# Reordering of the MLP up-projection: early block products taken in pairs, right-hand sums split into two stages, scratch ring resized

A Trainium2 kernel in Tile, reviewed for correctness before it was run.

## The reference

~~~python
import jax, jax.numpy as jnp
from jax import lax
import numpy as np
D_MODEL = 1024
BATCH = 1
SEQ = 1024
DEPTH = 2
N_MIXERS = 2
N_MLA = (DEPTH + 1) // 2
N_HGRN = DEPTH // 2
MLA_HEADS = 8
MLA_Q_LORA = 512
MLA_KV_LORA = 256
MLA_NOPE = 128
MLA_ROPE = 64
MLA_V = 128
ROPE_BASE = 10000.0
ATTN_BLOCK = 128
HGRN_HEADS = 8
HGRN_DK = D_MODEL // HGRN_HEADS
HGRN_DV = D_MODEL // HGRN_HEADS
HGRN_CHUNK = 32
D_FF = 4 * D_MODEL
EPS = 1e-6
kernel_name = "hybrid_mla_hgrn2_sqrelu_sandwich"
def rms_norm(x, g):
    xf = x.astype(jnp.float32)
    y = xf * lax.rsqrt(jnp.mean(xf * xf, axis=-1, keepdims=True) + EPS)
    return (y * g.astype(jnp.float32)).astype(x.dtype)
def rope_cos_sin(positions):
    inv_freq = jnp.power(ROPE_BASE, -jnp.arange(0, MLA_ROPE, 2, dtype=jnp.float32) / MLA_ROPE)
    ang = positions.astype(jnp.float32)[..., None] * inv_freq
    return jnp.cos(ang), jnp.sin(ang)
def apply_rope(t, cos, sin):
    tf = t.astype(jnp.float32)
    t1, t2 = jnp.split(tf, 2, axis=-1)
    return jnp.concatenate([t1 * cos - t2 * sin, t1 * sin + t2 * cos], axis=-1).astype(t.dtype)
def mla_mixer(h, cos, sin, w_in, q_norm, kv_norm, w_uq, w_ukv, w_o):
    B, S, _ = h.shape
    H = MLA_HEADS
    proj = h @ w_in
    c_q, c_kv, k_r = jnp.split(proj, [MLA_Q_LORA, MLA_Q_LORA + MLA_KV_LORA], axis=-1)
    q = (rms_norm(c_q, q_norm) @ w_uq).reshape(B, S, H, MLA_NOPE + MLA_ROPE)
    q_nope = q[..., :MLA_NOPE]
    q_rope = apply_rope(q[..., MLA_NOPE:], cos[:, :, None, :], sin[:, :, None, :])
    kv = (rms_norm(c_kv, kv_norm) @ w_ukv).reshape(B, S, H, MLA_NOPE + MLA_V)
    k_nope, v = kv[..., :MLA_NOPE], kv[..., MLA_NOPE:]
    k_rope = apply_rope(k_r, cos, sin)
    scale = (MLA_NOPE + MLA_ROPE) ** -0.5
    nb = S // ATTN_BLOCK
    qn_b = q_nope.reshape(B, nb, ATTN_BLOCK, H, MLA_NOPE).transpose(1, 0, 2, 3, 4)
    qr_b = q_rope.reshape(B, nb, ATTN_BLOCK, H, MLA_ROPE).transpose(1, 0, 2, 3, 4)
    k_pos = jnp.arange(S)
    def block(args):
        qn, qr, blk = args
        s = (jnp.einsum('bqhd,bkhd->bhqk', qn, k_nope)
             + jnp.einsum('bqhr,bkr->bhqk', qr, k_rope)).astype(jnp.float32) * scale
        q_pos = blk * ATTN_BLOCK + jnp.arange(ATTN_BLOCK)
        s = jnp.where(q_pos[:, None] >= k_pos[None, :], s, -jnp.inf)
        p = jax.nn.softmax(s, axis=-1).astype(v.dtype)
        return jnp.einsum('bhqk,bkhd->bqhd', p, v)
    o = lax.map(block, (qn_b, qr_b, jnp.arange(nb)))
    o = o.transpose(1, 0, 2, 3, 4).reshape(B, S, H * MLA_V)
    return o @ w_o
def hgrn2_mixer(h, lb, w_in, o_norm, w_o):
    B, S, _ = h.shape
    H, DK, DV, C = HGRN_HEADS, HGRN_DK, HGRN_DV, HGRN_CHUNK
    nc = S // C
    HK, HV = H * DK, H * DV
    proj = h @ w_in
    q_x, f_x, i_x, g_x = jnp.split(proj, [HK, 2 * HK, 2 * HK + HV], axis=-1)
    def heads(t, d):
        return t.astype(jnp.float32).reshape(B, nc, C, H, d).transpose(0, 3, 1, 2, 4)
    f = lb + (1.0 - lb) * jax.nn.sigmoid(f_x.astype(jnp.float32))
    q = heads(jax.nn.silu(q_x.astype(jnp.float32)), DK)
    k = heads(1.0 - f, DK)
    log_f = heads(jnp.log(f), DK)
    v = heads(i_x, DV)
    b = jnp.cumsum(log_f, axis=3)
    b_ref = b[:, :, :, C // 2:C // 2 + 1, :]
    b_last = b[:, :, :, -1:, :]
    q_rel = q * jnp.exp(b - b_ref)
    k_rel = k * jnp.exp(b_ref - b)
    causal = jnp.tril(jnp.ones((C, C), dtype=bool))
    a = jnp.where(causal, jnp.einsum('bhncd,bhnsd->bhncs', q_rel, k_rel), 0.0)
    o_intra = jnp.einsum('bhncs,bhnse->bhnce', a, v)
    q_dec = q * jnp.exp(b)
    k_dec = k * jnp.exp(b_last - b)
    chunk_decay = jnp.exp(b_last[:, :, :, 0, :])
    def step(state, xs):
        qd, kd, vc, dec = xs
        o_inter = jnp.einsum('bhcd,bhde->bhce', qd, state)
        state = dec[..., None] * state + jnp.einsum('bhcd,bhce->bhde', kd, vc)
        return state, o_inter
    mv = lambda t: jnp.moveaxis(t, 2, 0)
    s0 = jnp.zeros((B, H, DK, DV), jnp.float32)
    _, o_inter = lax.scan(step, s0, (mv(q_dec), mv(k_dec), mv(v), mv(chunk_decay)))
    o = o_intra + jnp.moveaxis(o_inter, 0, 2)
    o = o.transpose(0, 2, 3, 1, 4).reshape(B, S, H, DV)
    gate = jax.nn.silu(g_x.astype(jnp.float32)).reshape(B, S, H, DV)
    o = rms_norm(o, o_norm) * gate
    return o.reshape(B, S, HV).astype(h.dtype) @ w_o
def sq_relu_mlp(h, w1, w2):
    a = jax.nn.relu(h @ w1)
    return (a * a) @ w2
def setup_inputs(seed: int = 0) -> dict:
    key = jax.random.key(seed)
    ks = jax.random.split(key, 16)
    f32 = jnp.float32
    nrm = lambda k, shape, fan_in: jax.random.normal(k, shape, f32) * (fan_in ** -0.5)
    mla_in_w = MLA_Q_LORA + MLA_KV_LORA + MLA_ROPE
    hgrn_in_w = 3 * HGRN_HEADS * HGRN_DK + HGRN_HEADS * HGRN_DV
    return {
        "x": jax.random.normal(ks[0], (BATCH, SEQ, D_MODEL), f32),
        "positions": jnp.broadcast_to(jnp.arange(SEQ, dtype=jnp.int32), (BATCH, SEQ)),
        "norm_gains": 1.0 + 0.1 * jax.random.normal(ks[1], (DEPTH, 4, D_MODEL), f32),
        "mla_w_in": nrm(ks[2], (N_MLA, D_MODEL, mla_in_w), D_MODEL),
        "mla_q_norm": 1.0 + 0.1 * jax.random.normal(ks[3], (N_MLA, MLA_Q_LORA), f32),
        "mla_kv_norm": 1.0 + 0.1 * jax.random.normal(ks[4], (N_MLA, MLA_KV_LORA), f32),
        "mla_w_uq": nrm(ks[5], (N_MLA, MLA_Q_LORA, MLA_HEADS * (MLA_NOPE + MLA_ROPE)), MLA_Q_LORA),
        "mla_w_ukv": nrm(ks[6], (N_MLA, MLA_KV_LORA, MLA_HEADS * (MLA_NOPE + MLA_V)), MLA_KV_LORA),
        "mla_w_o": nrm(ks[7], (N_MLA, MLA_HEADS * MLA_V, D_MODEL), MLA_HEADS * MLA_V),
        "hgrn_w_in": nrm(ks[8], (N_HGRN, D_MODEL, hgrn_in_w), D_MODEL),
        "hgrn_lb_logits": 0.1 * jax.random.normal(ks[9], (DEPTH, HGRN_HEADS * HGRN_DK), f32),
        "hgrn_o_norm": 1.0 + 0.1 * jax.random.normal(ks[10], (N_HGRN, HGRN_DV), f32),
        "hgrn_w_o": nrm(ks[11], (N_HGRN, HGRN_HEADS * HGRN_DV, D_MODEL), HGRN_HEADS * HGRN_DV),
        "mlp_w1": nrm(ks[12], (DEPTH, D_MODEL, D_FF), D_MODEL),
        "mlp_w2": nrm(ks[13], (DEPTH, D_FF, D_MODEL), D_FF),
    }
def reference(x, positions, norm_gains, mla_w_in, mla_q_norm, mla_kv_norm, mla_w_uq, mla_w_ukv,
              mla_w_o, hgrn_w_in, hgrn_lb_logits, hgrn_o_norm, hgrn_w_o, mlp_w1, mlp_w2):
    cos, sin = rope_cos_sin(positions)
    p = jax.nn.softmax(hgrn_lb_logits.astype(jnp.float32), axis=0)
    lower_bounds = jnp.cumsum(p, axis=0) - p[0]
    h = x
    for layer in range(DEPTH):
        slot = layer // N_MIXERS
        a = rms_norm(h, norm_gains[layer, 0])
        if layer % N_MIXERS == 0:
            m = mla_mixer(a, cos, sin, mla_w_in[slot], mla_q_norm[slot], mla_kv_norm[slot],
                          mla_w_uq[slot], mla_w_ukv[slot], mla_w_o[slot])
        else:
            m = hgrn2_mixer(a, lower_bounds[layer], hgrn_w_in[slot], hgrn_o_norm[slot], hgrn_w_o[slot])
        h = h + rms_norm(m, norm_gains[layer, 1])
        a = rms_norm(h, norm_gains[layer, 2])
        h = h + rms_norm(sq_relu_mlp(a, mlp_w1[layer], mlp_w2[layer]), norm_gains[layer, 3])
    return h
_drawn_inputs = setup_inputs
def setup_inputs(seed=0):
    import zlib
    import numpy as np
    out = dict(_drawn_inputs(seed))
    spreads = {}
    factors = {'hgrn_lb_logits': 8.0}
    for name, (base, spread) in spreads.items():
        noise = np.random.default_rng([zlib.crc32(name.encode()), seed]).standard_normal(out[name].shape)
        drawn = base * np.exp(spread * noise) if base else spread * noise
        out[name] = __import__('jax').numpy.asarray(drawn.astype(out[name].dtype))
    for name, factor in factors.items():
        out[name] = (out[name] * factor).astype(out[name].dtype)
    return out
~~~

## The kernel before

This version passed the check below.

Parts that the change does not touch are left out, as marked.

~~~python
import math
from contextlib import ExitStack
import numpy as np
import concourse.bass as bass
import concourse.tile as tile
from concourse import mybir
from concourse._compat import with_exitstack
from concourse.masks import make_identity
F32 = mybir.dt.float32
F32R = mybir.dt.float32r
BF16 = mybir.dt.bfloat16
I32 = mybir.dt.int32
AF = mybir.ActivationFunctionType
ALU = mybir.AluOpType
AX = mybir.AxisListType
PSUM = bass.MemoryType.PSUM
DRAM = bass.MemoryType.DRAM
P = 128
S = 1024
D = 1024
NT = S // P
KT = D // P
H = 8
QL = 512
KVL = 256
NOPE = 128
ROPE = 64
VD = 128
FF = 4096
CH = 32
EPS = 1e-6
NEG = -1.0e30
ROPE_BASE = 10000.0
LAG = (150, 100, 250)
AHEAD = (150, 150)
EARLY = 8
SCALE = (NOPE + ROPE) ** -0.5
# ... lines 38 to 48 left out
def trunk(ctx, tc, x, x_t, positions, norm_gains, mla_w_in, mla_q_norm, mla_kv_norm, mla_w_uq, mla_w_ukv, mla_w_o,
          hgrn_w_in, hgrn_lb_logits, hgrn_o_norm, hgrn_w_o, mlp_w1, mlp_w2, out):
    nc = tc.nc
    PE, ACT, DVE, POOL, SP = nc.tensor, nc.scalar, nc.vector, nc.gpsimd, nc.sync
    def pool(stack, name, bufs=1, side=None, **kw):
        return stack.enter_context(tc.tile_pool(name=name, bufs=bufs, side=side, reuse_waits="tile", **kw))
    uid = [0]
    def new(p, shape, dt, tag, bufs=None):
        uid[0] += 1
        kw = {} if bufs is None else {"bufs": bufs}
        return p.tile(shape, dt, tag=tag, name=f"{tag}_{uid[0]}", **kw)
    def split(dst, src):
        ACT.activation(dst[:, 0], src, AF.Copy)
        DVE.tensor_tensor(dst[:, 1], src, dst[:, 0].bitcast(F32), ALU.subtract)
    def mm3(ps, lhs, rhs, start, stop, more=False):
        PE.matmul(ps, lhs[0], rhs[0], start=start, stop=False, skip_group_check=more)
        PE.matmul(ps, lhs[0], rhs[1], start=False, stop=False, skip_group_check=more)
# ... lines 66 to 69 left out
    dram = ctx.enter_context(tc.tile_pool(name="scratch", bufs=1, space=DRAM))
# ... lines 71 to 82 left out
    PG = pool(ctx, "pg", 2, space=PSUM)
# ... lines 84 to 101 left out
    def meansq(src, junk, out=None):
        s = small("ssq", 8, 8)[:, :1] if out is None else out
        ACT.activation(junk, src, AF.Square, scale=D ** -0.5, accum_out=s)
        return s
    def rstd_from(ms, more=None):
        r = small("rstd", 8, 8)[:, :1]
        if more is None:
            DVE.tensor_scalar(r, ms, EPS, None, ALU.add)
        else:
            DVE.scalar_tensor_tensor(r, ms, EPS, more, ALU.add, ALU.add)
        POOL.tensor_tensor(r, r, nhalf[:, :1], ALU.pow)
        return r
# ... lines 114 to 117 left out
    def cols_to_parts(wp, dst, row, n, dt=F32):
        k = n // P
        t = new(wp, [8, P], dt, f"ctp{dt}")
        SP.dma_start(t[:k], row.rearrange("(k p) -> k p", p=P))
        if dt is not F32:
            t2 = new(wp, [8, P], F32, "ctpf")
            DVE.tensor_copy(t2[:k], t[:k])
# ... lines 125 to 128 left out
    def split_scaled(dst, src, c):
        ACT.activation(dst[:, 0], src, AF.Copy, scale=c)
        DVE.scalar_tensor_tensor(dst[:, 1], src, c, dst[:, 0].bitcast(F32), ALU.mult, ALU.subtract)
    def into_features(xn, A, t, whole=False):
        for g in range(2):
            ps = new(PG, [P, 512], F32, "tr")
            for j in range(4):
                k = 4 * g + j
                PE.transpose(ps[:, j * P:(j + 1) * P], xn[:, k * P:(k + 1) * P], ident)
            if whole and (g, t // 4) == (0, 1):
                ACT.activation(A["whole"][:, t % 4], ps.rearrange("p (k q) -> p k q", q=P), AF.Copy)
            else:
                at = A[g, t // 4][:, :, :, (t % 4) * P:(t % 4 + 1) * P]
                split(at, ps.rearrange("p (k q) -> p k q", q=P))
    def token_scales(wp, xt, t):
        r = new(wp, [P, 1], F32, f"r{t}")
# ... lines 145 to 147 left out
        return r
    def finish_rows(wp, y, ms, gpost, gpre, src, dst, t, xt_bufs=2, xt=None, part=slice(0, D)):
        rows = slice(t * P, (t + 1) * P)
        if xt is None:
            xt = new(wp, [P, D], F32, "xt", xt_bufs)
            tc.keep_in_program_order(SP.dma_start(xt, src[rows, :]))
        if ms is None:
            ms = [meansq(y[:, n * 512:(n + 1) * 512], new(wp, [P, 512], BF16, "junk")) for n in range(2)]
        r = rstd_from(*ms)
        DVE.tensor_tensor(y[:, part], y[:, part], gpost[:, part], ALU.mult)
        DVE.scalar_tensor_tensor(xt, y, r, xt, ALU.mult, ALU.add)
        POOL.dma_start(dst[rows, :], xt)
        if gpre is not None:
            r = rstd_from(meansq(xt, y))
            DVE.scalar_tensor_tensor(y, xt, r, gpre, ALU.mult, ALU.mult)
    def finish(wp, y, ms, gpost, gpre, src, dst, A, t, lag, whole=False, xt_bufs=2):
        finish_rows(wp, y, ms, gpost, gpre, src, dst, t, xt_bufs)
        with tc.high_priority(offset=-lag):
            into_features(y, A, t, whole)
    lb = new(const, [P, H], F32, "lb")
    lb1 = new(const, [P, H], F32, "lb1")
    on = new(const, [P, 1], F32, "on")
    m1 = new(const, [P, P], I32, "m1")
    def hgrn_consts(wp):
# ... lines 172 to 182 left out
        DVE.tensor_tensor(mxl, l0, l1, ALU.max)
        POOL.tensor_tensor(l0, l0, mxl, ALU.subtract)
        POOL.tensor_tensor(l1, l1, mxl, ALU.subtract)
        ACT.activation(l0, l0, AF.Exp)
        ACT.activation(l1, l1, AF.Exp)
# ... lines 188 to 191 left out
        POOL.tensor_tensor(l1, l0, l1, ALU.add)
        POOL.tensor_tensor(lb, l1, l0, ALU.subtract)
        POOL.tensor_scalar(lb1, lb, -1.0, 1.0, ALU.mult, ALU.add)
    def mla():
        left, right = ExitStack(), ExitStack()
        R0 = pool(right, "mla_r0", side="right")
        ckvT = new(R0, [P, 2, 2, S], F32R, "ckvT")
        rs = ExitStack()
        gq = new(R0, [P, 4], F32, "gq")
        gkv = new(R0, [P, 2], F32, "gkv")
        R1 = own["sbuf"] = pool(rs, "mla_r1", side="right")
        cqT = new(R1, [P, 2, 4, S], F32R, "cqT")
        krt = new(R1, [P, NT, 2 * ROPE], F32, "krt")
        cos = new(R1, [P, NT, 32], F32, "cos")
        sin = new(R1, [P, NT, 32], F32, "sin")
        def wunit(src, n, gain=None, raw=None):
            if raw is None:
                raw = raw_tile()
            else:
# ... lines 211 to 219 left out
            w = w_tile()
            if gain is None:
                split(w[:, :, :n], raw[:, :n])
            else:
                m = n // gain.shape[-1]
# ... lines 225 to 227 left out
        ps0 = ExitStack()
        own["psum"] = pool(ps0, "p0mm", 4, space=PSUM)
        l0 = ExitStack()
        W0 = pool(l0, "mla_w0", side="left")
        A = new(W0, [P, 2, KT, S], F32R, "A")
        win = mla_w_in[0].rearrange("(k p) c -> p k c", p=P)
# ... lines 234 to 240 left out
        def tokens_in(t):
            for k in kparts(t):
                split(A[:, :, k, t * P:(t + 1) * P], xf[t][:, k])
        def load_x(t):
            xt = new(W0, [P, D], F32, "xt", 2)
# ... lines 246 to 266 left out
        def kv_out(t, ps):
# ... lines 268 to 272 left out
            for j in range(2):
                PE.transpose(pt[:, j * P:(j + 1) * P], cn[:, j * P:(j + 1) * P], ident)
            split(ckvT[:, :, :, t * P:(t + 1) * P], pt[:, :KVL].rearrange("p (k q) -> p k q", q=P))
        def q_out(t, ps):
            cn = new(W0, [P, 512], F32, "cn", 3)
# ... lines 278 to 280 left out
            for j in range(4):
                PE.transpose(pt[:, j * P:(j + 1) * P], cn[:, j * P:(j + 1) * P], ident)
            split(cqT[:, :, :, t * P:(t + 1) * P], pt.rearrange("p (k q) -> p k q", q=P))
        wkv = [wcols(QL, KVL + ROPE, 0)]
        xf = {0: load_xt(0)}
# ... lines 286 to 293 left out
        T = pool(tb, "tables", side="right")
# ... lines 295 to 327 left out
        DVE.tensor_scalar(kh, kh, 2.0 ** 11, None, ALU.mult)
        DVE.tensor_tensor(kl, kf, kh, ALU.subtract)
        parts, rest = two_pi_parts()
        for p_ in parts:
            DVE.scalar_tensor_tensor(angf, kh, -p_, angf, ALU.mult, ALU.add)
            DVE.scalar_tensor_tensor(angf, kl, -p_, angf, ALU.mult, ALU.add)
        DVE.scalar_tensor_tensor(angf, kf, -rest, angf, ALU.mult, ALU.add)
        lim = 3.1415925
        DVE.tensor_scalar(angf, angf, lim, -lim, ALU.min, ALU.max)
# ... lines 337 to 346 left out
        for d in range(2):
            POOL.tensor_tensor(kd[:, :, d, 0], kc[:, :, 0], ks[:, :, 1], ALU.subtract)
            POOL.tensor_tensor(kd[:, :, d, 1], ks[:, :, 0], kc[:, :, 1], ALU.add)
        wq = [wcols(0, QL, i) for i in range(4)]
# ... lines 351 to 353 left out
        for t in range(NT):
            q_out(t, proj_tile(t, wq, QL))
        tb.close()
        l0.close()
        Q = pool(left, "mla_q", side="left")
        q = new(Q, [P, 2, H, S], F32R, "q")
        lq = ExitStack()
        Q2 = pool(lq, "mla_qr", side="left")
        qrt = new(Q2, [P, NT, 512], F32, "qrt")
        krS = new(Q2, [P, S], F32R, "krS")
# ... lines 364 to 367 left out
        l1 = ExitStack()
        W1 = pool(l1, "mla_w1", side="left")
        wuq = mla_w_uq[0].rearrange("(k p) (h c) -> p k h c", p=P, c=NOPE + ROPE)
        wr = [wunit(wuq[:, 2 * i:2 * i + 2, :, NOPE:], 1024, gq[:, 2 * i:2 * i + 2]) for i in range(2)]
        for t in range(NT):
# ... lines 373 to 385 left out
            o = qrt[:, t, :].rearrange("p (h a b) -> p h a b", a=2, b=32)
            POOL.tensor_tensor(o[:, :, 0], a[:, :, 0], b[:, :, 1], ALU.subtract)
            POOL.tensor_tensor(o[:, :, 1], b[:, :, 0], a[:, :, 1], ALU.add)
        for n in range(2):
# ... lines 390 to 393 left out
            ACT.activation(krS[:, c], pt, AF.Copy)
            DVE.tensor_tensor(krL[:, c], pt, krS[:, c].bitcast(F32), ALU.subtract)
        for h in range(H):
            w = wunit(wuq[:, :, h, :NOPE], 512, gq)
            for n in range(2):
# ... lines 399 to 402 left out
                split_scaled(q[:, :, h, n * 512:(n + 1) * 512], ps, SCALE)
        l1.close()
        rs.close()
        ps0.close()
        ps1 = ExitStack()
        psc = pool(ps1, "psc", 2, space=PSUM)
        ra = ExitStack()
        R2 = pool(ra, "mla_att", side="right")
        wukv = mla_w_ukv[0].rearrange("(k p) c -> p k c", p=P)
        wkvs, kTs, qSs, vch = {}, {}, {}, {}
# ... lines 413 to 418 left out
        def keys(h, n):
# ... lines 420 to 423 left out
            for k in range(2):
                c0 = k * 512 + (h % 2) * 256
                mm3(ps, (wkv[:, 0, c0:c0 + NOPE], wkv[:, 1, c0:c0 + NOPE]),
                    (ckvT[:, 0, k, n * 512:(n + 1) * 512], ckvT[:, 1, k, n * 512:(n + 1) * 512]), k == 0, k == 1)
            split(kTs[h][:, :, n * 512:(n + 1) * 512], ps)
        def qrope(h):
            qd = new(R2, [P, NT, 2, ROPE], F32R, "qd")
            src = qrt[:, :, h * ROPE:(h + 1) * ROPE]
            ACT.activation(qd[:, :, 0], src, AF.Copy, scale=SCALE)
            DVE.scalar_tensor_tensor(qd[:, :, 1], src, SCALE, qd[:, :, 0].bitcast(F32), ALU.mult, ALU.subtract)
            qS = qSs[h] = new(R2, [P, S], F32R, "qS", 2)
            for n in range(2):
# ... lines 436 to 439 left out
        def values(hp, cch):
# ... lines 441 to 450 left out
            v = vch[hp, cch] = new(R2, [P, 2, 512], F32R, "v", 6)
            split(v, ps)
        def scores(h, j):
            pts = []
            kT, qS = kTs[h], qSs[h]
            for i in (2 * j, 2 * j + 1):
                L = (i + 1) * P
# ... lines 458 to 479 left out
        def attend(h, j, pts):
            po = new(PG, [P, 512], F32, "mm")
            for c in range(j + 1):
# ... lines 483 to 489 left out
                pT = new(R2, [P, 2, 512], F32R, "pT", 5)
                split(pT[:, :, :n], pt[:, :n])
                v = vch[h // 2, c]
                for kk in range(2):
                    vc = slice(kk * 256 + (h % 2) * P, kk * 256 + (h % 2 + 1) * P)
                    lo = 0 if c < j or kk == 0 else P
                    cc = slice(kk * 256, kk * 256 + 256 - lo)
                    mm3(po[:, lo:256], (v[:, 0, vc], v[:, 1, vc]), (pT[:, 0, cc], pT[:, 1, cc]),
                        c == 0 and kk == 0, c == j and kk == 1)
            split(q[:, :, h, j * 256:(j + 1) * 256], po[:, :256])
        load_w(0)
        keys(0, 0)
# ... lines 502 to 506 left out
        for si, (h, j) in enumerate(steps):
# ... lines 508 to 526 left out
            pend = nxt
        ra.close()
        lq.close()
        right.close()
        ps1.close()
        return q, left
    q, qstack = mla()
    G = own["sbuf"] = pool(ctx, "global", side="right")
    def wunit(src, shape):
# ... lines 536 to 538 left out
        w = w_tile()
        split(w, raw)
        return w
    PM = own["psum"] = pool(ctx, "pmm", 2, space=PSUM)
    own.update(n=4, m=3, k=4)
    for _ in range(2):
        new(G, [P, 1024], F32, "raw")
        new(G, [P, 2, 1024], F32R, "w", 4)
        new(G, [P, 512], F32, "he", 2)
    act = {}
    def open_A(mlp_only=False):
        act["stack"] = ExitStack()
        p = pool(act["stack"], "acts", side="right")
        A = act["A"] = {}
        for g in range(2):
            for th in range(2):
                if (g, th) != (0, 1) or not mlp_only:
                    A[g, th] = new(p, [P, 2, KT // 2, 512], F32R, f"A{g}{th}")
        if mlp_only:
            act["whole"] = ExitStack()
            A["whole"] = new(pool(act["whole"], "whole", side="right"), [P, 4, KT // 2, P], F32, "whole")
    def close_A():
        act.pop("stack").close()
        act.pop("A")
    with qstack:
        with tc.tile_pool(name="mla_wo", bufs=1, side="left", reuse_waits="tile") as wp:
            wv = mla_w_o[0].rearrange("(k p) c -> p k c", p=P)
            ms0 = new(wp, [P, NT], F32, "ms0")
            for n in range(2):
                ws = [wunit(wv[:, 2 * i:2 * i + 2, n * 512:(n + 1) * 512], (2, 512)) for i in range(4)]
                if n == 0:
                    open_A(True)
                    gpost = row_bcast(wp, "gpost", norm_gains[0, 1], D)
                    gpre = row_bcast(wp, "gpre", norm_gains[0, 2], D)
                for t in range(NT):
                    ps = bank()
                    for h in range(H):
                        w = ws[h // 2]
                        c = slice((h % 2) * 512, (h % 2 + 1) * 512)
                        tk = slice(t * P, (t + 1) * P)
                        mm3(ps, (q[:, 0, h, tk], q[:, 1, h, tk]), (w[:, 0, c], w[:, 1, c]), h == 0, h == H - 1)
                    y = new(wp, [P, D], F32, "y", 3)
                    if n == 0:
                        meansq(ps, y[:, :512], ms0[:, t:t + 1])
                        ACT.activation(y[:, :512], ps, AF.Copy)
                        SP.dma_start(ysp[t * P:(t + 1) * P, :], y[:, :512])
                    else:
                        SP.dma_start(y[:, :512], ysp[t * P:(t + 1) * P, :])
                        ms1 = meansq(ps, y[:, 512:])
                        ACT.activation(y[:, 512:], ps, AF.Copy)
                        finish(wp, y, (ms1, ms0[:, t:t + 1]), gpost, gpre, x, res[0], act["A"], t, LAG[0], True, 3)
    NP = FF // 256
    hsp = new(dram, [7, NP * P, 512], F32, "hsp")
    psp = new(dram, [EARLY * P, 512], F32, "psp")
    def mlp_up(layer):
        A = act["A"]
        w1 = mlp_w1[layer].rearrange("(k p) c -> p k c", p=P)
        with tc.tile_pool(name=f"up{layer}", bufs=1, side="left", reuse_waits="tile") as wp:
            NH, NM = (7, 4) if layer == 0 else (4, 8)
            new(wp, [P, 512], F32, "h", NH)
            new(wp, [P, 1024], F32, "s", 3)
            T2 = new(wp, [P, 2, 4, 512], F32R, "T2")
            T3 = new(wp, [P, 2, 4, 512], F32R, "T3")
            T4 = new(wp, [P, 2, 4, 512], F32R, "T4")
            new(wp, [P, 1024], F32, "raw")
            B11, B12, B21, B22 = A[0, 0], A["whole"], A[1, 0], A[1, 1]
            T1 = A[0, 1] if (0, 1) in A else new(wp, [P, 2, 4, 512], F32R, "T1")
            def f32(x):
                return x.bitcast(F32)
            def tsums():
                for k in range(0, 4, 2):
                    def part(X, i):
                        return f32(X[:, i, k:k + 2])
                    def tmp():
                        return new(wp, [P, 1024], F32, "s", 3).rearrange("p (k c) -> p k c", c=512)
                    a, b, c = tmp(), tmp(), tmp()
                    b12 = B12[:, :, k:k + 2].rearrange("p t k q -> p k t q")
                    def by_tile(x):
                        return x.rearrange("p k (t q) -> p k t q", q=P)
                    DVE.tensor_tensor(by_tile(b), b12, by_tile(part(B11, 0)), ALU.subtract)
                    DVE.tensor_tensor(b, b, part(B11, 1), ALU.subtract)
                    d = c
                    DVE.tensor_tensor(d, part(B22, 0), b, ALU.subtract)
                    DVE.tensor_tensor(d, d, part(B22, 1), ALU.add)
                    split(T2[:, :, k:k + 2], d)
                    DVE.tensor_tensor(by_tile(a), by_tile(part(B22, 0)), b12, ALU.subtract)
                    DVE.tensor_tensor(a, a, part(B22, 1), ALU.add)
                    split(T1[:, :, k:k + 2], b)
                    split(T3[:, :, k:k + 2], a)
                    e = d
                    DVE.tensor_tensor(e, part(B21, 0), d, ALU.subtract)
                    DVE.tensor_tensor(e, e, part(B21, 1), ALU.add)
                    split(T4[:, :, k:k + 2], e)
            def product(ps, w, X, more=False):
                for k in range(4):
                    mm3(ps, (w[:, 0, k], w[:, 1, k]), (X[:, 0, k], X[:, 1, k]), not more and k == 0, k == 3, more)
            hs = {"n": 0, "more": None, "r": 0}
            ring = ["he"] * 2 + ["h"] * NH + ["h2"] * NM
            def h512():
                tag = ring[hs["n"] % len(ring)]
                hs["n"] += 1
                p, bufs = {"he": (G, 2), "h": (wp, NH), "h2": (hs["more"], NM)}[tag]
                return new(p, [P, 512], F32, tag, bufs)
            def raw_early(p):
                own["n"] += 1
                r = new(G0 if own["n"] % 2 else G, [P, 1024], F32, "raw").rearrange("p (k c) -> p k c", c=P)
                SP.dma_start(r, w1[:, :, p * 256:p * 256 + P])
                return r
            def raw_half(p, kh):
                hs["r"] += 1
                r = new((wp, G0, G)[hs["r"] % 3], [P, 1024], F32, "raw").rearrange("p (k c) -> p k c", c=256)
                SP.dma_start(r, w1[:, kh * 4:(kh + 1) * 4, p * 256:(p + 1) * 256])
                return r
            def w_parts(src):
                own["w"] = own.get("w", 0) + 1
                w = new(G0, [P, 2, 1024], F32R, "w", 1) if own["w"] % 5 == 0 else new(G, [P, 2, 1024], F32R, "w", 4)
                n = src.shape[1] * src.shape[2]
                v = w[:, :, :n].rearrange("p i (k c) -> p i k c", c=src.shape[2])
                split(v, src)
                return v
            def spill(i, p, h):
                POOL.dma_start(hsp[i, p * P:(p + 1) * P, :], h)
            def act2(h, src):
                ACT.activation(h, src, AF.Relu)
                ACT.activation(h, h, AF.Square)
            def first_two(p, wa):
                a = new(PG, [P, 512], F32, "mm")
                product(a, wa, B11)
                sP1 = h512() if p >= EARLY else new(G, [P, 512], F32, "he", 2)
                ACT.activation(sP1, a, AF.Copy)
                return a, sP1
            def add_second(p, a, w12):
                product(a, w12[:, :, :, :P], B21, True)
                h11 = h512() if p >= EARLY else new(G, [P, 512], F32, "he", 2)
                act2(h11, a)
                spill(0, p, h11)
                return h11
            def others(p, rA, rB, wb, sP1, h11, second=None):
                s12 = new(wp, [P, 1024], F32, "s", 3).rearrange("p (k c) -> p k c", c=256)
                s34 = new(wp, [P, 1024], F32, "s", 3).rearrange("p (k c) -> p k c", c=256)
                DVE.tensor_tensor(s12[:, :, :P], rA[:, :, P:], rB[:, :, P:], ALU.add)
                DVE.tensor_tensor(s12[:, :, P:], s12[:, :, :P], rA[:, :, :P], ALU.subtract)
                wS12 = w_parts(s12)
                DVE.tensor_tensor(s34[:, :, :P], rA[:, :, :P], rA[:, :, P:], ALU.subtract)
                DVE.tensor_tensor(s34[:, :, P:], rB[:, :, :P], s12[:, :, P:], ALU.subtract)
                b = new(PG, [P, 512], F32, "tr")
                product(b, wS12[:, :, :, P:], T2)
                U = h512()
                DVE.tensor_tensor(U, b, sP1, ALU.add)
                if second is not None:
                    h11 = second()
                wS34 = w_parts(s34)
                c = new(PM, [P, 512], F32, "mm")
                product(c, wS12[:, :, :, :P], T1)
                X5 = h512()
                DVE.tensor_tensor(X5, c, U, ALU.add)
                d = new(PM, [P, 512], F32, "c")
                product(d, wS34[:, :, :, :P], T3)
                h22 = h512()
                DVE.tensor_tensor(h22, d, X5, ALU.add)
                product(c, wS34[:, :, :, P:], B22, True)
                h12 = X5
                DVE.tensor_tensor(h12, c, U, ALU.add)
                product(d, wb, T4, True)
                h21 = U
                DVE.tensor_tensor(h21, d, U, ALU.add)
                for h in (h22, h12, h21):
                    act2(h, h)
                spill(3, p, h22)
                s1 = h512()
                DVE.tensor_tensor(s1, h12, h22, ALU.add)
                spill(4, p, s1)
                s2 = h512()
                DVE.tensor_tensor(s2, s1, h11, ALU.subtract)
                spill(5, p, s2)
                s3 = h12
                DVE.tensor_tensor(s3, h11, h12, ALU.subtract)
                spill(6, p, s3)
                spill(1, p, h21)
                s4 = h512()
                DVE.tensor_tensor(s4, h21, s2, ALU.subtract)
                spill(2, p, s4)
            for p in range(EARLY):
                with tc.high_priority(offset=AHEAD[layer]):
                    w12 = w_parts(raw_early(p))
                    a, sP1 = first_two(p, w12[:, :, :4])
                    POOL.dma_start(psp[p * P:(p + 1) * P, :], sP1)
                    add_second(p, a, w12[:, :, 4:])
            tsums()
            act["whole"].close()
            hs["more"] = pool(act["stack"], f"more{layer}", side="right")
            for p in range(NP):
                rA, rB = raw_half(p, 0), raw_half(p, 1)
                if p < EARLY:
                    h11 = h512()
                    SP.dma_start(h11, hsp[0, p * P:(p + 1) * P, :])
                    sP1 = h512()
                    SP.dma_start(sP1, psp[p * P:(p + 1) * P, :])
                    others(p, rA, rB, w_parts(rB[:, :, P:]), sP1, h11)
                else:
                    a, sP1 = first_two(p, w_parts(rA[:, :, :P]))
                    wb = w_parts(rB)
                    others(p, rA, rB, wb[:, :, :, P:], sP1, None, lambda: add_second(p, a, wb))
    def mlp_down(layer, src, dst, gpre_row):
        w2 = mlp_w2[layer].rearrange("(q g p) c -> p g q c", g=2, p=P)
        with tc.tile_pool(name=f"down{layer}", bufs=1, side="left", reuse_waits="tile") as wp:
            sr = ExitStack()
            wr = pool(sr, f"downr{layer}", side="right")
            NC = 2
            KC = NP // NC
            own["s"] = 0
            def piece(tag, p, bufs, k, n):
                t = new(p, [P, 2, 512], F32, tag, bufs)
                tc.keep_in_program_order(SP.dma_start(t, w2[:, k, n[0]:n[0] + 2, n[1] * 512:(n[1] + 1) * 512]))
                return t
            def passing():
                own["n"] += 1
                own["s"] += 1
                return (new(G0 if own["n"] % 2 else G, [P, 1024], F32, "raw") if own["s"] % 3 or own["s"] < 5 else
                        new(wr, [P, 1024], F32, "sx", 1)).rearrange("p (k c) -> p k c", c=512)
            def sparts(i, q):
                r = passing()
                SP.dma_start(r, hsp[i].rearrange("(q p) c -> p q c", p=P)[:, q:q + 2, :])
                return parts(r)
            def parts(src, own_tile=False):
                own["w"] = own.get("w", 0) + 1
                if own_tile:
                    w = new(wr, [P, 2, 1024], F32R, "wx", 4)
                elif own["w"] % 5 == 0:
                    w = new(G0, [P, 2, 1024], F32R, "w", 1)
                else:
                    w = new(G, [P, 2, 1024], F32R, "w", 4)
                v = w.rearrange("p i (k c) -> p i k c", c=512)
                split(v, src)
                return v
            for c in range(NC):
                last = c == NC - 1
                qs = [c * KC + 2 * i for i in range(KC // 2)]
                s11, s21, s22 = {}, {}, {}
                def first11(q):
                    r = passing()
                    SP.dma_start(r, w2[:, 0, q:q + 2, :512])
                    return r
                def load11(q):
# ... lines 783 to 787 left out
                def load12(q):
                    return piece("s12", wr, 3, 0, (q, 1))
                def t1(q):
                    b12 = load12(q)
                    load11(q)
                    tc.keep_in_program_order(DVE.tensor_tensor(s11[q], b12, s11[q], ALU.subtract))
                    return s11[q]
                def load22(q):
                    s22[q] = piece("s22", wr, KC // 2, 1, (q, 1))
                    return s22[q]
                def sums(q):
                    tc.keep_in_program_order(DVE.tensor_tensor(s11[q], s22[q], s11[q], ALU.subtract))
                    tc.keep_in_program_order(DVE.tensor_tensor(s21[q], s21[q], s11[q], ALU.subtract))
                def t3(q):
                    b12 = load12(q)
                    tc.keep_in_program_order(DVE.tensor_tensor(s22[q], s22[q], b12, ALU.subtract))
                def factors(i, q, right, own_tile=False):
                    wS = sparts(i, q)
                    return wS, parts(right(q), own_tile)
                def two(bank, tt, wS, wT, kk, first, end, more):
                    tk = slice(tt * P, (tt + 1) * P)
                    mm3(bank, (wS[:, 0, kk, tk], wS[:, 1, kk, tk]), (wT[:, 0, kk], wT[:, 1, kk]), first, end, more)
                def product(i, banks, right, more=False, after=None, n1=4):
                    for n, q in enumerate(qs[:n1]):
                        wS, wT = factors(i, q, right)
                        if after is not None:
                            after(q)
                        for kk in range(2):
                            for tt in range(4):
                                two(banks[tt], tt, wS, wT, kk, not more and n == 0 and kk == 0, n == 3 and kk == 1, more)
                def by_tiles(i, banks, right, n1, done, own_tile, then=None):
                    fs = [factors(i, q, right, own_tile) for q in qs[n1:]]
                    if then is not None:
                        then()
                    for tt in range(4):
                        for n, (wS, wT) in enumerate(fs):
# ... lines 824 to 828 left out
                if c == 0:
                    y = [new(wp, [P, D], F32, f"y{t}") for t in range(4)]
                    new(wp, [P, 2, 512], F32, "s21", KC // 2)
                    U = [new(wp, [P, 512], F32, f"u{t}") for t in range(4)]
# ... lines 833 to 837 left out
                def gather(out, banks, base=None):
                    for o, b, s in zip(out, banks, base or [None] * 4):
                        if c == 0 and base is None:
                            ACT.activation(o, b, AF.Copy)
                        else:
                            DVE.tensor_tensor(o, b, o if s is None else s, ALU.add)
                c11, c12 = [v[:, :512] for v in y[:4]], [v[:, 512:] for v in y[:4]]
                c21, c22 = [v[:, :512] for v in y[4:]], [v[:, 512:] for v in y[4:]]
                first, second = [(PG, "mm"), (PG, "tr")], [(PM, "mm"), (PM, "c")]
                if c % 2:
                    first, second = second, first
                X = four(*first)
                product(0, X, first11)
# ... lines 851 to 853 left out
                if last:
                    for to in (c12, c22, c21):
                        for t in range(4):
                            DVE.tensor_tensor(to[t], to[t], U[t], ALU.add)
                    gpost = row_bcast(wp, "gpost", norm_gains[layer, 3], D)
                    ms11 = []
                    for t in range(4):
                        ms11.append(meansq(c11[t], new(wp, [P, 512], BF16, "junk"), new(wp, [P, 1], F32, f"ms{t}")))
                        DVE.tensor_tensor(c11[t], c11[t], gpost[:, :512], ALU.mult)
                Y = four(*second)
# ... lines 864 to 867 left out
                X = four(*first)
                product(5, X, s11.get, after=t3)
                gather(c12, X, c12)
                if last:
                    gpre = None if gpre_row is None else row_bcast(wp, "gpre", gpre_row, D)
                    for t in range(4):
                        ms12 = meansq(c12[t], new(wp, [P, 512], BF16, "junk"))
                        finish_rows(wp, y[t], [ms11[t], ms12], gpost, gpre, src, dst, t, xt=rows_in("s11", t),
                                    part=slice(512, D))
                product(6, X, s22.get, True)
                gather(c22, X, c22)
                if not last:
                    product(3, X, s21.get, True)
                    gather(c21, X)
                elif gpre is not None:
                    sr.close()
                    wr = wp
                    open_A()
                    for t in range(4):
                        with tc.high_priority(offset=-LAG[1]):
                            into_features(y[t], act["A"], t)
                    def done(t):
                        DVE.tensor_tensor(c21[t], X[t], c21[t], ALU.add)
# ... lines 891 to 895 left out
                else:
# ... lines 897 to 911 left out
                    by_tiles(3, X, s21.get, 0, done, True, lambda: xts.extend(rows_in("s21", 4 + t) for t in range(4)))
                    sr.close()
    def mlp(layer, src, dst, gpre_row):
        mlp_up(layer)
        close_A()
        mlp_down(layer, src, dst, gpre_row)
    mlp(0, res[0], res[1], norm_gains[1, 0])
    def hgrn(src, dst):
        st = ExitStack()
        wp = pool(st, "hgrn", side="left")
        pc = PM
        A = act["A"]
# ... lines 924 to 972 left out
        def core_elementwise(h):
# ... lines 974 to 980 left out
            kr = t512("kr")
            DVE.tensor_tensor(c16(kr), b3, b3[:, :, CH // 2:CH // 2 + 1].to_broadcast([P, 16, CH]), ALU.subtract)
            qd = t512("qd")
            DVE.tensor_tensor(qd, qq, eb, ALU.mult)
# ... lines 985 to 989 left out
            e3 = t512("e1", 2)
            POOL.tensor_tensor(c16(e3), b3[:, :, CH - 1:CH].to_broadcast([P, 16, CH]), b3, ALU.subtract)
            ACT.activation(e3, e3, AF.Exp)
            DVE.tensor_tensor(kk, kk, e3, ALU.mult)
# ... lines 994 to 1066 left out
        def gated(h, po, o):
# ... lines 1068 to 1078 left out
            oT_[h] = new(wp, [P, 2, 512], F32R, "oT", 2)
            split(oT_[h], g)
        def out_part(half, pr):
            heads = (2 * pr, 2 * pr + 1)
            wo = [wunit(hgrn_w_o[0, h * P:(h + 1) * P, :], (1024,)) for h in heads]
            for t4 in range(4):
# ... lines 1085 to 1094 left out
                if pr == 3:
                    finish(wp, acc[:, t4, :], None, gpost, gpre, src, dst, A, half * 4 + t4, LAG[2],
                           whole=half == 1)
        steps = [(half, h) for half in range(2) for h in range(H)]
        proj_fq(0, 0)
# ... lines 1100 to 1103 left out
        AT = [new(wp, [P, 4, P], F32, f"AT{i}") for i in range(2)]
# ... lines 1105 to 1110 left out
        for si, (half, h) in enumerate(steps):
# ... lines 1112 to 1124 left out
            proj_g(half, h)
            if acc is None:
                gpost = row_bcast(wp, "gpost", norm_gains[1, 1], D)
                gpre = row_bcast(wp, "gpre", norm_gains[1, 2], D)
                act["whole"] = ExitStack()
                acc = new(pool(act["whole"], "acc", side="right"), [P, 4, D], F32, "acc")
                A["whole"] = acc[:, :, :512].rearrange("p t (k q) -> p t k q", q=P)
            gated(h, *po)
            if queue:
# ... lines 1134 to 1136 left out
        out_part(*queue.pop())
        st.close()
    hgrn(res[1], res[2])
    mlp(1, res[2], out, None)
_INS = ["x", "x_t", "positions", "norm_gains", "mla_w_in", "mla_q_norm", "mla_kv_norm", "mla_w_uq", "mla_w_ukv", "mla_w_o",
        "hgrn_w_in", "hgrn_lb_logits", "hgrn_o_norm", "hgrn_w_o", "mlp_w1", "mlp_w2"]
def kernel(**inputs):
# ... lines 1144 to 1147 left out
    for name in _INS:
        a = np.ascontiguousarray(inputs["x"][0].T if name == "x_t" else inputs[name])
        arrays[f"in_{name}_dram"] = a
        args.append(nc.dram_tensor(f"in_{name}_dram", a.shape, mybir.dt.from_np(a.dtype), kind="ExternalInput").ap())
    args.append(nc.dram_tensor("out_0_dram", (1, S, D), F32, kind="ExternalOutput").ap())
# ... lines 1153 to 1157 left out
~~~

## The change

The up-projection uses a Strassen-like scheme with four right-hand sums, T1 to T4. The change issues the early products in pairs, so that the tensor engine has a second bank to fill while the first one is copied out. It also computes T1 and T2 first and defers T3 and T4 into the first full trip, so that the first product needing T2 has less work ahead of it. SBUF stays constant: two `h` buffers are exchanged for one more `s` buffer.

~~~diff
--- before.py
+++ after.py
@@ -593,50 +593,57 @@
     def mlp_up(layer):
         A = act["A"]
         w1 = mlp_w1[layer].rearrange("(k p) c -> p k c", p=P)
         with tc.tile_pool(name=f"up{layer}", bufs=1, side="left", reuse_waits="tile") as wp:
-            NH, NM = (7, 4) if layer == 0 else (4, 8)
+            NH, NM, NS = (5, 4, 4) if layer == 0 else (2, 8, 4)
             new(wp, [P, 512], F32, "h", NH)
-            new(wp, [P, 1024], F32, "s", 3)
+            new(wp, [P, 1024], F32, "s", NS)
             T2 = new(wp, [P, 2, 4, 512], F32R, "T2")
             T3 = new(wp, [P, 2, 4, 512], F32R, "T3")
             T4 = new(wp, [P, 2, 4, 512], F32R, "T4")
             new(wp, [P, 1024], F32, "raw")
             B11, B12, B21, B22 = A[0, 0], A["whole"], A[1, 0], A[1, 1]
             T1 = A[0, 1] if (0, 1) in A else new(wp, [P, 2, 4, 512], F32R, "T1")
             def f32(x):
                 return x.bitcast(F32)
-            def tsums():
-                for k in range(0, 4, 2):
-                    def part(X, i):
-                        return f32(X[:, i, k:k + 2])
-                    def tmp():
-                        return new(wp, [P, 1024], F32, "s", 3).rearrange("p (k c) -> p k c", c=512)
-                    a, b, c = tmp(), tmp(), tmp()
-                    b12 = B12[:, :, k:k + 2].rearrange("p t k q -> p k t q")
-                    def by_tile(x):
-                        return x.rearrange("p k (t q) -> p k t q", q=P)
-                    DVE.tensor_tensor(by_tile(b), b12, by_tile(part(B11, 0)), ALU.subtract)
-                    DVE.tensor_tensor(b, b, part(B11, 1), ALU.subtract)
-                    d = c
-                    DVE.tensor_tensor(d, part(B22, 0), b, ALU.subtract)
-                    DVE.tensor_tensor(d, d, part(B22, 1), ALU.add)
+            def tmp():
+                return new(wp, [P, 1024], F32, "s", NS).rearrange("p (k c) -> p k c", c=512)
+            def part(X, i, k):
+                return f32(X[:, i, k:k + 2])
+            def by_tile(x):
+                return x.rearrange("p k (t q) -> p k t q", q=P)
+            def b12(k):
+                return B12[:, :, k:k + 2].rearrange("p t k q -> p k t q")
+            t2s = {}
+            def tsums12():
+                for k in (0, 2):
+                    b, d = tmp(), tmp()
+                    DVE.tensor_tensor(by_tile(b), b12(k), by_tile(part(B11, 0, k)), ALU.subtract)
+                    DVE.tensor_tensor(b, b, part(B11, 1, k), ALU.subtract)
+                    DVE.tensor_tensor(d, part(B22, 0, k), b, ALU.subtract)
+                    DVE.tensor_tensor(d, d, part(B22, 1, k), ALU.add)
                     split(T2[:, :, k:k + 2], d)
-                    DVE.tensor_tensor(by_tile(a), by_tile(part(B22, 0)), b12, ALU.subtract)
-                    DVE.tensor_tensor(a, a, part(B22, 1), ALU.add)
                     split(T1[:, :, k:k + 2], b)
+                    t2s[k] = d
+            def tsums34():
+                for k in (0, 2):
+                    e = t2s[k]
+                    DVE.tensor_tensor(e, part(B21, 0, k), e, ALU.subtract)
+                    DVE.tensor_tensor(e, e, part(B21, 1, k), ALU.add)
+                    split(T4[:, :, k:k + 2], e)
+                for k in (0, 2):
+                    a = tmp()
+                    DVE.tensor_tensor(by_tile(a), by_tile(part(B22, 0, k)), b12(k), ALU.subtract)
+                    DVE.tensor_tensor(a, a, part(B22, 1, k), ALU.add)
                     split(T3[:, :, k:k + 2], a)
-                    e = d
-                    DVE.tensor_tensor(e, part(B21, 0), d, ALU.subtract)
-                    DVE.tensor_tensor(e, e, part(B21, 1), ALU.add)
-                    split(T4[:, :, k:k + 2], e)
             def product(ps, w, X, more=False):
                 for k in range(4):
                     mm3(ps, (w[:, 0, k], w[:, 1, k]), (X[:, 0, k], X[:, 1, k]), not more and k == 0, k == 3, more)
             hs = {"n": 0, "more": None, "r": 0}
             ring = ["he"] * 2 + ["h"] * NH + ["h2"] * NM
             def h512():
                 tag = ring[hs["n"] % len(ring)]
+                assert tag != "h2" or hs["more"]
                 hs["n"] += 1
                 p, bufs = {"he": (G, 2), "h": (wp, NH), "h2": (hs["more"], NM)}[tag]
                 return new(p, [P, 512], F32, tag, bufs)
             def raw_early(p):
@@ -672,14 +679,16 @@
                 h11 = h512() if p >= EARLY else new(G, [P, 512], F32, "he", 2)
                 act2(h11, a)
                 spill(0, p, h11)
                 return h11
-            def others(p, rA, rB, wb, sP1, h11, second=None):
-                s12 = new(wp, [P, 1024], F32, "s", 3).rearrange("p (k c) -> p k c", c=256)
-                s34 = new(wp, [P, 1024], F32, "s", 3).rearrange("p (k c) -> p k c", c=256)
+            def others(p, rA, rB, wb, sP1, h11, second=None, then=None):
+                s12 = new(wp, [P, 1024], F32, "s", NS).rearrange("p (k c) -> p k c", c=256)
                 DVE.tensor_tensor(s12[:, :, :P], rA[:, :, P:], rB[:, :, P:], ALU.add)
                 DVE.tensor_tensor(s12[:, :, P:], s12[:, :, :P], rA[:, :, :P], ALU.subtract)
                 wS12 = w_parts(s12)
+                if then is not None:
+                    then()
+                s34 = new(wp, [P, 1024], F32, "s", NS).rearrange("p (k c) -> p k c", c=256)
                 DVE.tensor_tensor(s34[:, :, :P], rA[:, :, :P], rA[:, :, P:], ALU.subtract)
                 DVE.tensor_tensor(s34[:, :, P:], rB[:, :, :P], s12[:, :, P:], ALU.subtract)
                 b = new(PG, [P, 512], F32, "tr")
                 product(b, wS12[:, :, :, P:], T2)
@@ -717,25 +726,30 @@
                 spill(1, p, h21)
                 s4 = h512()
                 DVE.tensor_tensor(s4, h21, s2, ALU.subtract)
                 spill(2, p, s4)
-            for p in range(EARLY):
+            for p in range(0, EARLY, 2):
                 with tc.high_priority(offset=AHEAD[layer]):
-                    w12 = w_parts(raw_early(p))
-                    a, sP1 = first_two(p, w12[:, :, :4])
-                    POOL.dma_start(psp[p * P:(p + 1) * P, :], sP1)
-                    add_second(p, a, w12[:, :, 4:])
-            tsums()
-            act["whole"].close()
-            hs["more"] = pool(act["stack"], f"more{layer}", side="right")
+                    w12, first = {}, {}
+                    for i in (p, p + 1):
+                        w12[i] = w_parts(raw_early(i))
+                        first[i], sP1 = first_two(i, w12[i][:, :, :4])
+                        POOL.dma_start(psp[i * P:(i + 1) * P, :], sP1)
+                    for i in (p, p + 1):
+                        add_second(i, first[i], w12[i][:, :, 4:])
+            tsums12()
+            def rest():
+                tsums34()
+                act["whole"].close()
+                hs["more"] = pool(act["stack"], f"more{layer}", side="right")
             for p in range(NP):
                 rA, rB = raw_half(p, 0), raw_half(p, 1)
                 if p < EARLY:
                     h11 = h512()
                     SP.dma_start(h11, hsp[0, p * P:(p + 1) * P, :])
                     sP1 = h512()
                     SP.dma_start(sP1, psp[p * P:(p + 1) * P, :])
-                    others(p, rA, rB, w_parts(rB[:, :, P:]), sP1, h11)
+                    others(p, rA, rB, w_parts(rB[:, :, P:]), sP1, h11, then=rest if p == 0 else None)
                 else:
                     a, sP1 = first_two(p, w_parts(rA[:, :, :P]))
                     wb = w_parts(rB)
                     others(p, rA, rB, wb[:, :, :, P:], sP1, None, lambda: add_second(p, a, wb))
~~~

## The check

The check is the build for the chip, then a run in the instruction-level simulator with its race detector on. The run must end, and the outputs must be finite and agree with the reference within bounds. The ways it can end:

A. it passes
B. a data race: two accesses to the same memory (SBUF, PSUM or DRAM) that nothing orders, a PSUM bank conflict among them
C. a semaphore race: a wait that different increments can meet, or an increment or clear that is not ordered with a wait and can change what the wait sees
D. deadlock or hang: instructions wait on each other for ever, whether the build finds the cycle, the simulator stops, or the run times out
E. NaN or inf turns up in an output or on the way
F. wrong values: finite, but they differ from the reference by more than the check allows
G. a read of memory that was never written or still holds another tile's data, or an access out of bounds
H. the build refuses the kernel: no space, an operand or instruction that the hardware rules do not allow, or a check of the builder such as low-precision accumulation
I. the chip stops the program with an error

## The review, before the run

**Slots of tag `s` (most risk).** The T2 sums now stay live in `t2s` from `tsums12` until `tsums34`.
- The first writes run b0, d0, b2, d2, s12, a0, a2, s34, with `NS` = 4.
- Under strict rotation s12 takes b0's slot, whose last reader is the T1 split. a0 takes d0's slot, which is done after the T4 split. a2 takes b2's slot and s34 takes d2's.
- Each previous owner has its last access earlier in the code, so no cycle arises. At most three tiles are live at once.
- `s34` is now created after `then()`, so creation order matches first-write order.

**Values of T1 to T4.** T1 = B12−B11, T2 = B22−T1, T4 = B21−T2 and T3 = B22−B12, as before.
- `e = t2s[k]` is overwritten in place only after `split(T2..., d)` has read it, and Tile tracks that hazard.
- `DVE.tensor_tensor(e, part(B21, 0, k), e, ALU.subtract)` aliases exactly, as the old `e = d` did.
- All four k planes of each T are written before `product(b, ..., T2)` in code order.

**Closing `whole` and opening `more`.** `rest()` runs once, inside `others` for p = 0.
- The last reads of B12 are in `tsums34`, before `act["whole"].close()`. No other right-side pool opens in between.
- Sizes match: 4×2 KiB against 8 KiB in layer 0, and 8×2 KiB against the 16 KiB `acc` in layer 1.
- In p = 0 only h11 and sP1 are taken before `rest()`, at ring positions 0 and 1, both `he`. The first `h2` is at position 7 in layer 0 (s4) and position 4 in layer 1 (h22). Both come after `hs["more"]` is set, so the assert holds.

**Ring length.** Each trip takes 8 tiles, and the ring is 2+5+4 = 11 in layer 0 and 2+2+8 = 12 in layer 1. The tile 11 or 12 back always belongs to an earlier trip, all of whose accesses are already in the code. The shorter ring can cost overlap but cannot close a cycle.

**Early pairs, PSUM.** `a` comes from `PG` tag `mm`, with two banks. A pair holds both, and the next pair waits for the `act2` read of the older one.
- The continuation `product(a, ..., B21, True)` issues no start. The partner's start matmul clears written-bits only in its own bank, so the partial sum survives. The Trainium skill's PSUM page gives the 2 KiB bank as the extent of that clear.
- The ScalarE copy into `sP1` precedes the second product in code, so the write after the read is ordered.

**Early pairs, SBUF.** The `he` order becomes sP1, sP1, h11, h11 over two slots, each released by its POOL store. Two `w12` tiles are live against five `w` slots (four in G, one in G0). Any `w` slot returns five calls later, and no `w` outlives that: `wb` from a full trip sits at 4p+1 and its slot returns at 4p+6, in the next trip. `raw` dies after each `w_parts`.

**DRAM.** `psp[i*P:...]` and `hsp[0, i]` use `i` for both members of the pair and cover 0 to 7. The later `SP.dma_start` reads use the same rows through tracked tiles.

**Space.** Layer 0 goes from 14+12 to 10+16 KiB, and layer 1 from 8+12 to 4+16 KiB. Neither grows.

**Python details.** `then=rest if p == 0 else None` is a keyword argument, and the p ≥ EARLY call still passes `second` positionally. The lambda is consumed within its trip. `b12`, `part` and `tmp` are local to `mlp_up`.

**DVE shapes.** The 4-D `by_tile` and `b12(k)` operands are unchanged.

**Least trust.** The place is `rest()` in the middle of `others`: it is entered while d0 and d2 still hold `s` slots, and it swaps a pool. The slot sequence above closes it, because program order alone is feasible for every tag.

Chances: A 88%, B 2%, C 1%, D 4%, E 1%, F 2%, G 1%, H 1%, I 0%.

Forecast: A

## The result

The version passed the check. It also gave the right result on a Trainium2 chip.

## Why

No earlier try and no run with a part left out is shown. The explanation rests on the code and on one passing run, together with a right result on a Trainium2 chip.

**Scratch tag `s`.** In code order the first writes are b0, d0, b2, d2, s12, a0, a2, s34, over `NS` = 4 slots. Taken in rotation, s12 follows b0, a0 follows d0, a2 follows b2, and s34 follows d2.
- The last access to b0 and b2 is `split(T1[:, :, k:k + 2], b)` in `tsums12`. The last access to d0 and d2 is `split(T4[:, :, k:k + 2], e)`, which precedes `a = tmp()` because `tsums34` runs the T4 loop first.
- Putting the T3 loop first would keep d0 and d2 alive while a0 and a2 ask for slots. In rotation, a0 would then wait for a T4 split that stands later in the code. Whether reordering would rescue that is not run.

**The sums.** `DVE.tensor_tensor(e, part(B21, 0, k), e, ALU.subtract)` overwrites the T2 sum in place. The read in `split(T2[:, :, k:k + 2], d)` stands earlier, and Tile orders the later write behind it. Each T is built by the same operations on the same operands as before. Only the order between the sums moved.

**The swap of pools.** B12 is still read in `tsums34` by `b12(k)`. `rest()` calls `tsums34()` before `act["whole"].close()`. Had the close stayed directly after the first sums, where the old code had it, the T3 sums would have read B12 after its pool was given up (not run).

**The first use of `h2`.** `h11` and `sP1` take ring positions 0 and 1 before `rest()` runs, and both are `he`.
- In layer 0 the first `h2` is position 7, which is s4. In layer 1 it is position 4, which is h22. Both come after `hs["more"]` is set.
- Passing `rest` at trip 1 instead of `p == 0` would put the T3 product of trip 0 before the write of T3, and trip 0 would reach `assert tag != "h2" or hs["more"]` with `hs["more"]` still None (not run).

**The shorter ring.** A trip takes eight tiles: h11, sP1, U, X5, h22, s1, s2, s4. The ring holds 2+5+4 = 11 tiles in layer 0 and 2+2+8 = 12 in layer 1. Each slot's previous owner, where it has one, therefore belongs to an earlier trip or to the early pairs. With a ring of six, and slots taken in rotation, s2 would take the slot of the `h11` that its own subtraction reads in the first eight trips (not run).

**The pairs in PSUM.** `PG` gives tag `mm` two banks, and a pair fills exactly those two.
- The partner's first matmul has `start` set and clears written-bits only in its own bank, which is the extent that the Trainium skill's "PSUM — Partial Sum Buffer" page gives.
- `product(a, w12[:, :, :, :P], B21, True)` issues no start, so it adds to the kept partial sum. The copy `ACT.activation(sP1, a, AF.Copy)` stands before it, and Tile orders the accumulation after that read.
- Groups of three would make the third `a` need a bank whose release, in `add_second`, comes later in the code (not run).

**The pairs in SBUF.** The order is sP1, sP1, h11, h11 over two `he` slots. Each sP1 is freed by its own `POOL.dma_start` into `psp`, which depends on nothing later. Two live `w12` tiles fit the five `w` slots.

**Space.** `h` plus `s` is 26 KiB before and after in layer 0, and 20 KiB before and after in layer 1.

**Not settled.** The slot order actually taken is not shown, nor whether four `s` slots were needed or only helpful. Nothing printed gives the kernel's time, so any gain from the pairing is open.

## On a chip

A simulator pass leaves open whether the engines' real timing and the chip's own written-bits agree with the model: the skill's "PSUM — Partial Sum Buffer" page says that a lost accumulation on the chip gives wrong numbers without an error. Here the chip run gave the right result, which closes that question for the run made and says nothing about speed.

## The review in hindsight

The forecast was right. The deciding step was the slot count for tag `s`: it listed the eight first writes, matched each of the last four to the tile whose slot it takes, and showed that "Each previous owner has its last access earlier in the code". The same method was then applied to the ring (eight tiles a trip against 11 and 12), the two `mm` banks, and the moment at which `hs["more"]` is set.

It also placed the last read of B12 before `act["whole"].close()`, which is the point where deferring part of the sums could most easily have gone wrong.

The slot table assumes strict rotation. The review added the liveness count of three tiles, which does not depend on that assumption, so the conclusion does not hang on it. No real flaw shows in the steps that carry the forecast.

## What to carry to other kernels

When part of a computation is deferred past a pool's close, list every later read of the old pool's tiles and every first write into the new pool, and place both against the moved close in code order. When a temporary is kept alive across a stage, write out the first writes of its tag and check that each slot's previous owner has its last access earlier in the code. When accumulation groups are interleaved, count the banks that are open at once against the slots of the tag, and check that a group's start flag falls only in its own bank.
